# A change to a kernel

A Trainium2 kernel in Tile for eight cores. Each change is traced through the code before it is run; then its result is given, and at the end why.

## The reference

~~~python
import jax, jax.numpy as jnp
from jax import lax
import numpy as np
D_MODEL = 2048
BATCH = 1
SEQ = 1024
DEPTH = 1
CHUNK = 64
EPS = 1e-6
D_A = D_MODEL // 2
A_HEADS = 8
A_DK = D_A // A_HEADS
A_DV = D_A // A_HEADS
D_B = D_MODEL // 2
CONV_W = 3
N_BRANCH = 2
IN_SIZES = (D_A, D_A, D_A, D_A, D_B, D_B, D_B, D_B)
IN_COLS = sum(IN_SIZES)
kernel_name = "hgrn2_shortconv_gated_hybrid"
def rms_norm(x, gain):
    xf = x.astype(jnp.float32)
    y = xf * lax.rsqrt(jnp.mean(xf * xf, axis=-1, keepdims=True) + EPS)
    return (y * gain.astype(jnp.float32)).astype(x.dtype)
def hgrn2_chunkwise(q, log_f, k, v):
    bsz, s, h, dk = q.shape
    dv = v.shape[-1]
    n = s // CHUNK
    q, log_f, k = (t.reshape(bsz, n, CHUNK, h, dk) for t in (q, log_f, k))
    v = v.reshape(bsz, n, CHUNK, h, dv)
    b = jnp.cumsum(log_f, axis=2)
    b_mid = b[:, :, CHUNK // 2 - 1:CHUNK // 2]
    b_last = b[:, :, CHUNK - 1:]
    q_rel = q * jnp.exp(b - b_mid)
    k_rel = k * jnp.exp(b_mid - b)
    scores = jnp.einsum('bnthd,bnshd->bnhts', q_rel, k_rel)
    causal = jnp.tril(jnp.ones((CHUNK, CHUNK), dtype=bool))
    scores = jnp.where(causal, scores, 0.0)
    o_intra = jnp.einsum('bnhts,bnshv->bnthv', scores, v)
    d_state = jnp.einsum('bnshd,bnshv->bnhdv', k * jnp.exp(b_last - b), v)
    decay = jnp.exp(b_last[:, :, 0])
    def step(state, inp):
        ds_c, dec_c = inp
        return dec_c[..., None] * state + ds_c, state
    state0 = jnp.zeros((bsz, h, dk, dv), jnp.float32)
    _, state_before = lax.scan(step, state0, (jnp.moveaxis(d_state, 1, 0), jnp.moveaxis(decay, 1, 0)))
    state_before = jnp.moveaxis(state_before, 0, 1)
    o_inter = jnp.einsum('bnthd,bnhdv->bnthv', q * jnp.exp(b), state_before)
    return (o_intra + o_inter).reshape(bsz, s, h, dv)
def causal_depthwise_conv(u, w, bias):
    s = u.shape[1]
    up = jnp.pad(u, ((0, 0), (CONV_W - 1, 0), (0, 0)))
    y = bias
    for j in range(CONV_W):
        y = y + w[j] * up[:, j:j + s]
    return y
def setup_float32(seed: int = 0) -> dict:
    key = jax.random.key(0)
    ks = jax.random.split(key, 16)
    f32 = jnp.float32
    nrm = lambda k, shape, scale: (jax.random.normal(k, shape, f32) * scale)
    return {
        "x": nrm(ks[0], (BATCH, SEQ, D_MODEL), 1.0),
        "c": nrm(ks[1], (BATCH, D_MODEL), 1.0),
        "w_ada": nrm(ks[2], (DEPTH, D_MODEL, 3 * D_MODEL), D_MODEL ** -0.5),
        "b_ada": nrm(ks[3], (DEPTH, 3 * D_MODEL), 0.02),
        "g_pre": 1.0 + nrm(ks[4], (DEPTH, D_MODEL), 0.02),
        "w_in": nrm(ks[5], (DEPTH, D_MODEL, IN_COLS), D_MODEL ** -0.5),
        "lb_logits": nrm(ks[6], (DEPTH + 1, D_A), 0.1),
        "g_head_a": 1.0 + nrm(ks[7], (DEPTH, A_DV), 0.02),
        "conv_w": nrm(ks[8], (DEPTH, CONV_W, D_B), CONV_W ** -0.5),
        "conv_b": nrm(ks[9], (DEPTH, D_B), 0.02),
        "w_up_a": nrm(ks[10], (DEPTH, D_A, D_MODEL), D_A ** -0.5),
        "w_up_b": nrm(ks[11], (DEPTH, D_B, D_MODEL), D_B ** -0.5),
        "w_merge": nrm(ks[12], (DEPTH, D_MODEL, N_BRANCH * D_MODEL), D_MODEL ** -0.5),
        "b_merge": nrm(ks[13], (DEPTH, N_BRANCH * D_MODEL), 0.02),
        "w_o": nrm(ks[14], (DEPTH, D_MODEL, D_MODEL), D_MODEL ** -0.5),
        "g_post": 1.0 + nrm(ks[15], (DEPTH, D_MODEL), 0.02),
    }
def reference_float32(x, c, w_ada, b_ada, g_pre, w_in, lb_logits, g_head_a, conv_w, conv_b,
              w_up_a, w_up_b, w_merge, b_merge, w_o, g_post):
    bsz, s, _ = x.shape
    split_at = [int(v) for v in np.cumsum(IN_SIZES)[:-1]]
    lb_all = jnp.cumsum(jax.nn.softmax(lb_logits.astype(jnp.float32), axis=0), axis=0)
    c_act = jax.nn.silu(c)
    for l in range(DEPTH):
        mod = jnp.einsum('bd,de->be', c_act, w_ada[l]) + b_ada[l]
        shift, scale, gate = (m[:, None, :] for m in jnp.split(mod, 3, axis=-1))
        h = rms_norm(x, g_pre[l]) * (1.0 + scale) + shift
        proj = jnp.einsum('bsd,de->bse', h, w_in[l])
        q_a, f_a, i_a, z_a, gate_bb, gate_cc, v_b, z_b = jnp.split(proj, split_at, axis=-1)
        lb = lb_all[l]
        f = lb + (1.0 - lb) * jax.nn.sigmoid(f_a.astype(jnp.float32))
        log_f = jnp.log(f)
        k_a = 1.0 - f
        heads = lambda t: t.reshape(bsz, s, A_HEADS, -1)
        o_a = hgrn2_chunkwise(heads(q_a.astype(jnp.float32)), heads(log_f), heads(k_a),
                              heads(i_a.astype(jnp.float32)))
        o_a = rms_norm(o_a, g_head_a[l]).reshape(bsz, s, D_A).astype(x.dtype)
        y_a = o_a * jax.nn.silu(z_a)
        conv_out = causal_depthwise_conv(gate_cc * v_b, conv_w[l], conv_b[l])
        y_b = gate_bb * conv_out * jax.nn.silu(z_b)
        p_a = jnp.einsum('bse,ed->bsd', y_a, w_up_a[l])
        p_b = jnp.einsum('bse,ed->bsd', y_b, w_up_b[l])
        merge = jax.nn.sigmoid(jnp.einsum('bsd,de->bse', h, w_merge[l]) + b_merge[l])
        m_a, m_b = jnp.split(merge, N_BRANCH, axis=-1)
        out = jnp.einsum('bsd,de->bse', m_a * p_a + m_b * p_b, w_o[l])
        x = x + gate * rms_norm(out, g_post[l])
    return x
_drawn_inputs = setup_float32
def setup_float32(seed=0):
    import zlib
    import numpy as np
    out = dict(_drawn_inputs(seed))
    spreads = {}
    factors = {'g_pre': 3.018,
     'lb_logits': 3.998,
     'g_head_a': 64.0,
     'conv_b': 37.842,
     'b_merge': 8.0,
     'g_post': 14.766}
    for name, (base, spread) in spreads.items():
        noise = np.random.default_rng([zlib.crc32(name.encode()), seed]).standard_normal(out[name].shape)
        drawn = base * np.exp(spread * noise) if base else spread * noise
        out[name] = __import__('jax').numpy.asarray(drawn.astype(out[name].dtype))
    for name, factor in factors.items():
        out[name] = (out[name] * factor).astype(out[name].dtype)
    return out
def setup_inputs():
    return {k: jnp.asarray(v).astype(jnp.bfloat16) for k, v in setup_float32(0).items()}
def reference(**inputs):
    out = reference_float32(**{k: v.astype(jnp.float32) for k, v in inputs.items()})
    return jax.tree.map(lambda v: v.astype(jnp.bfloat16), out)
~~~

## The kernel

This version passes the check below.

~~~python
from concourse import mybir
import concourse.bass as bass
from concourse.libnrt import ArmIdentity, get_fabric
from concourse.masks import make_identity
BF = mybir.dt.bfloat16
F32 = mybir.dt.float32
U16 = mybir.dt.uint16
A = mybir.AluOpType
AF = mybir.ActivationFunctionType
G = [list(range(8))]
EPS = 1e-6
D = 2048
KT = 16
def input_shard_spec():
    ax = ("core_a", "core_b", "hbm")
    return {
        "w_up_a": (None, None, ax),
        "w_up_b": (None, None, ax),
        "g_head_a": (None, None),
    }
def kernel(tc, ins, outs):
    nc = tc.nc
    out = outs[0]
    x = ins["x"][0]
    w_ada = ins["w_ada"][0]
    w_in = ins["w_in"][0]
    w_merge = ins["w_merge"][0]
    w_o = ins["w_o"][0]
    pid = nc.sync.partition_id()
    with tc.sbuf_pool(name="sb", bufs=1) as sb, tc.sbuf_pool(name="wk", bufs=1) as wk, \
            tc.psum_pool(name="ps", bufs=1) as pp:
        def slot(i, shape, name, dt=BF):
            return sb.tile(shape, dt, name=name, tag=f"t{i}")
        def big(name, shape=None, dt=F32):
            return pp.tile(shape or [128, 512], dt, name=name, tag="big", bufs=4)
        def tr(name, shape, dt):
            return pp.tile(shape, dt, name=name, tag="tr", bufs=2)
        def sc(name, shape, dt=F32):
            return pp.tile(shape, dt, name=name, tag="sc", bufs=1)
        def ob(name, shape, dt=F32):
            return pp.tile(shape, dt, name=name, tag="ob", bufs=1)
        nosync = mybir.DependencyInfo(mybir.DependencyClass.NoSync, mybir.DependencyReason.DATA)
        sync = mybir.DependencyInfo(mybir.DependencyClass.Sync, mybir.DependencyReason.DATA)
        last = {}
        def keep(key, one):
            if key in last:
                tc.add_manual_dep(one.ins, last[key].ins.name, nosync, reason="issue order")
            last[key] = one
            return one
        def ld(out, in_):
            return keep("ld", nc.sync.dma_start(out=out, in_=in_))
        def ln_exp_tables():
            tc.add_manual_dep(nc.scalar.preload_act_table_set("natural_log_exp_and_others").ins, last["act"].ins.name, nosync,
                              reason="table order")
        def act(*a, **k):
            return keep("act", nc.scalar.activation(*a, **k))
        last["act"] = nc.scalar.preload_act_table_set("natural_log_exp_and_others")
        vec = sb.tile([16, 128], BF, name="vec")
        vecb = sb.tile([16, 128], BF, name="vecb")
        vecc = sb.tile([4, 128], BF, name="vecc")
        xr = [slot(12, [128, D], "xr0"), slot(13, [128, D], "xr1"), slot(14, [128, 512], "xr2"), slot(18, [128, D], "xr3")]
        nc.scalar.dma_start(out=vec[:, :], in_=ins["c"][0].rearrange("(r p) -> r p", p=128))
        for i in range(2):
            ld(xr[i][:], x[128 * i:128 * i + 128, :])
        ld(vecb[:, :], ins["g_pre"][0].rearrange("(r p) -> r p", p=128))
        ada = [slot(j, [128, 4, 512], f"ada{j}") for j in range(3)]
        ada += [slot(3, [128, 2, 512], "ada3"), slot(7, [128, 2, 512], "ada4")]
        ada_v = w_ada.rearrange("(k p) e -> p k e", p=128)
        ld(ada[0][:], ada_v[:, 0:4, bass.ds(pid * 512, 512)])
        ld(vecc[:, :], ins["b_ada"][0][bass.ds(pid * 512, 512)].rearrange("(r p) -> r p", p=128))
        for t, k in ((ada[1], 4), (ada[2], 8), (ada[3], 12), (ada[4], 14)):
            ld(t[:], ada_v[:, k:k + t.shape[1], bass.ds(pid * 512, 512)])
        def ada_k(k):
            return ada[k // 4][:, k % 4, :] if k < 12 else ada[k // 2 - 3][:, k % 2, :]
        for g in range(4):
            ld(xr[2][32 * g:32 * g + 32, :], x[256:512, 512 * g:512 * g + 512][bass.ds(pid * 32, 32), :])
        wm = [slot(8 + j, [128, 4, 2, 256], f"wm{j}") for j in range(4)]
        wm_v = w_merge.rearrange("(k p) (b e) -> p k b e", p=128, b=2)
        def after(load, event):
            tc.add_manual_dep(load.ins, event.ins.name, sync, reason="the exchange takes the DMA engines first")
            return load
        def load_wm(j, b):
            return ld(wm[j][:, :, b, :], wm_v[:, 4 * j:4 * j + 4, b, bass.ds(pid * 256, 256)])
        for j in range(2):
            load_wm(j, 0)
        ident = sb.tile([128, 128], BF, name="ident")
        make_identity(nc, ident[:])
        ones = sb.tile([128, 128], BF, name="ones")
        nc.gpsimd.memset(ones[:], 1.0)
        onef = wk.tile([128, 128], F32, name="onef", tag="b")
        nc.gpsimd.memset(onef[:], 1.0)
        eps = sb.tile([128, 1], F32, name="eps")
        nc.vector.memset(eps[:], EPS)
        pm = sb.tile([128, 128], F32, name="pm")
        nc.gpsimd.memset(pm[:], 0.0)
        for s in (-96, -64, -32, 0, 32, 64, 96):
            nc.gpsimd.affine_select(out=pm[:], in_=pm[:], compare_op=A.not_equal, fill=1.0, base=s,
                                    pattern=[[-1, 128]], channel_multiplier=1)
        pmb = sb.tile([128, 128], BF, name="pmb")
        nc.gpsimd.tensor_copy(pmb[:], pm[:])
        def dv(one):
            return keep("dve", one)
        vps = sc("vps", [128, 16], BF)
        nc.tensor.transpose(vps[:], vec[:], ident[0:16, 0:16])
        Vc = sb.tile([128, 16], F32, name="Vc")
        dv(nc.vector.tensor_copy(Vc[:], vps[:]))
        ce = sb.tile([128, 16], F32, name="ce")
        act(ce[:], Vc[:], AF.Exp, scale=-1.0)
        cd = sb.tile([128, 16], F32, name="cd")
        dv(nc.vector.tensor_scalar(cd[:], ce[:], 1.0, None, A.add))
        cr = sb.tile([128, 16], F32, name="cr")
        dv(nc.vector.reciprocal(cr[:], cd[:]))
        cs = sb.tile([128, 16, 2], BF, name="cs")
        dv(nc.vector.tensor_tensor(cs[:, :, 0], cr[:], Vc[:], A.mult))
        c2 = sb.tile([128, 16], F32, name="c2")
        dv(nc.vector.tensor_tensor(c2[:], cr[:], Vc[:], A.mult))
        dv(nc.vector.tensor_tensor(cs[:, :, 1], c2[:], cs[:, :, 0], A.subtract))
        xT = [big(f"xT{j}", [128, 4, 256], BF) for j in range(4)]
        for i in range(2):
            for k in range(KT):
                nc.tensor.transpose(xT[k // 4][:, k % 4, 128 * i:128 * i + 128], xr[i][:, 128 * k:128 * k + 128], ident[:])
        vpb = tr("vpb", [128, 16], BF)
        nc.tensor.transpose(vpb[:], vecb[:], ident[0:16, 0:16])
        V = sb.tile([128, 16], F32, name="V")
        nc.scalar.copy(V[:], vpb[:])
        facs = sb.tile([128, 32], F32, name="facs")
        nc.gpsimd.memset(facs[:, 0:16], 1.0)
        nc.gpsimd.tensor_copy(facs[:, 16:32], V[:])
        offs = sb.tile([128, 8], F32, name="offs")
        nc.gpsimd.memset(offs[:, 0:4], 0.0)
        nc.gpsimd.memset(offs[:, 4:8], 1.0)
        fac = sb.tile([128, 4], F32, name="fac")
        pool_pid = nc.gpsimd.partition_id()
        nc.gpsimd.tensor_copy(fac[:], facs[:, bass.ds(pool_pid * 4, 4)])
        off = sb.tile([128, 1], F32, name="off")
        nc.gpsimd.tensor_copy(off[:], offs[:, bass.ds(pool_pid, 1)])
        mps = ob("mps", [128, 4])
        def mps_part(lo, hi):
            for k in range(lo, hi):
                for c in range(4):
                    for p in range(2):
                        one = nc.tensor.matmul(mps[:, c:c + 1], ada_k(k)[:, 128 * c:128 * c + 128], cs[:, k, p:p + 1],
                                               start=(k == 0 and c == 0 and p == 0), stop=False, skip_group_check=True)
                        if k == lo and c == 0 and p == 0 and lo:
                            pe(one)
                if k == 0:
                    for c in range(4):
                        nc.tensor.matmul(mps[:, c:c + 1], vecc[:], ident[0:4, c:c + 1], start=False, stop=False,
                                         skip_group_check=True)
            return one
        one = mps_part(0, 1)
        last["pe"] = one
        dg = wk.tile([128, 4, 128], F32, name="dg", tag="lf")
        rps = sc("rps", [128, 449])
        Rt = wk.tile([128, 448], F32, name="Rt", tag="th")
        xR = sb.tile([128, KT, 256], F32, name="xR", tag="ys1")
        ss = [sb.tile([128, 1], F32, name=f"xss{i}") for i in range(4)]
        COL = [0, 128, 256, 384]
        ROWS = [128, 128, 128, 64]
        junks = [slot((15, 16, 17, 16)[i], [128, 512 if i == 2 else D], f"junk{i}") for i in range(4)]
        def sq(i):
            rows = ROWS[i]
            junk = junks[i]
            if i != 1:
                act(junk[0:rows, :], xr[i][0:rows, :], AF.Square, accum_out=ss[i][0:rows, :])
            else:
                dv(nc.vector.scalar_tensor_tensor(junk[0:rows, :], xr[i][0:rows, :], 1.0, xr[i][0:rows, :],
                                                  A.mult, A.mult, accum_out=ss[i][0:rows, :]))
        def rstd(i):
            rstd_a(i)
            rstd_b(i)
        xrs = {}
        def rstd_a(i):
            rows = ROWS[i]
            ln = sb.tile([128, 1], F32, name=f"xln{i}")
            total = ss[i]
            if i == 2:
                total = rps[:, 448:449]
                pe(nc.tensor.matmul(total, pm[:], ss[2][:], start=True, stop=True, skip_group_check=True))
            act(ln[0:rows, :], total[0:rows, :], AF.Ln, scale=1.0 / D, bias=eps[0:rows, :])
            rs = sb.tile([128, 1], F32, name=f"xrs{i}")
            act(rs[0:rows, :], ln[0:rows, :], AF.Exp, scale=-0.5)
            xrs[i] = rs
        def rstd_b(i):
            rstd_dg(i)
            rstd_mm(i)
        dgb = [wk.tile([128, 2, 128], BF, name=f"dgb{i}") for i in range(2)]
        def rstd_dg(i):
            rows, rs = ROWS[i], xrs[i]
            eye = ident[0:rows, 0:rows]
            if i < 2:
                dv(nc.vector.tensor_scalar(dg[0:rows, i, 0:rows], eye, rs[0:rows, 0:1], None, A.mult))
            else:
                hi, lo = (dgb[i - 2][0:rows, j, 0:rows] for j in range(2))
                dv(nc.vector.tensor_scalar(hi, eye, rs[0:rows, 0:1], None, A.mult))
                dv(nc.vector.scalar_tensor_tensor(lo, eye, rs[0:rows, 0:1], hi, A.mult, A.subtract))
        def rstd_mm(i):
            rows = ROWS[i]
            o = rps[:, COL[i]:COL[i] + rows]
            if i < 2:
                pe(nc.tensor.matmul(o, onef[0:rows, :], dg[0:rows, i, 0:rows], start=True, stop=True, skip_group_check=True))
            else:
                for j in range(2):
                    pe(nc.tensor.matmul(o, ones[0:rows, :], dgb[i - 2][0:rows, j, 0:rows], start=(j == 0), stop=(j == 1),
                                        skip_group_check=True))
        def pe(one):
            return keep("pe", one)
        xTo = [tr("xToA", [128, 4, 128], BF), tr("xToB", [128, KT, 64], BF)]
        xRo = [sb.tile([128, KT, 32], F32, name="xRoA", tag="ys0"), slot(15, [128, KT, 64], "xRoB", F32)]
        def own_t(i):
            rows = ROWS[2 + i]
            for k in range(4 if i == 0 else KT):
                pe(nc.tensor.transpose(xTo[i][:, k, :], xr[2 + i][0:rows, 128 * k:128 * k + 128], ident[0:rows, 0:rows]))
        def own_r(i):
            lo, rows = COL[2 + i], ROWS[2 + i]
            dv(nc.vector.tensor_copy(Rt[:, lo:lo + rows], rps[:, lo:lo + rows]))
            if i == 0:
                dv(nc.vector.tensor_tensor(xRo[0][:].rearrange("p (g j) t -> p g j t", g=4),
                                           xTo[0][:].rearrange("p j (g t) -> p g j t", g=4),
                                           Rt[:, lo:lo + 128].rearrange("p (g t) -> p g t", g=4).unsqueeze(2)
                                           .to_broadcast([128, 4, 4, 32]), A.mult))
            else:
                dv(nc.vector.tensor_tensor(xRo[1][:], xTo[1][:],
                                           Rt[:, lo:lo + rows].unsqueeze(1).to_broadcast([128, KT, rows]), A.mult))
        sq(0)
        sq(1)
        rstd(0)
        rstd(1)
        dv(nc.vector.tensor_copy(Rt[:, 0:256], rps[:, 0:256]))
        def xr_part(j):
            dv(nc.vector.tensor_tensor(xR[:, 4 * j:4 * j + 4, :], xT[j][:],
                                       Rt[:, 0:256].unsqueeze(1).to_broadcast([128, 4, 256]), A.mult))
        xs = slot(16, [128, 4, 256], "xs")
        keep("act", nc.scalar.copy(xs[:], xT[3][:]))
        nc.gpsimd.tensor_tensor(xR[:, 12:16, :], xs[:], Rt[:, 0:256].unsqueeze(1).to_broadcast([128, 4, 256]), A.mult)
        for j in range(2):
            xr_part(j)
        one = mps_part(1, KT)
        pe(one)
        mymod = sb.tile([128, 4], F32, name="mymod")
        mod_made = dv(nc.vector.scalar_tensor_tensor(mymod[:], mps[:], off[:, 0:1], fac[:], A.add, A.mult))
        xr_part(2)
        mod = sb.tile([128, 8, 4], F32, name="mod")
        with tc.collective(replica_groups=G, shared_outs=[mod[:]], sems=2) as mc:
            recv, sent = mc.sems
            inc = mc.remote_dma_broadcast_einops(mod[:], mymod[:], remote_sem=recv, repeat="R p f -> S p R f", local_sem=sent)
            mc.wait_inc(recv, inc, acquire=[mod[:]])
        after(load_wm(2, 0), mod_made)
        load_wm(3, 0)
        for j in range(4):
            load_wm(j, 1)
        warm = big("warm")
        def fill(n, w=512):
            for _ in range(n):
                pe(nc.tensor.matmul(warm[:, 0:w], ident[:], ada[2][:, 3, 0:w], start=True, stop=True))
        own_t(0)
        sq(2)
        fill(1, 384)
        rstd_a(2)
        fill(2)
        fill(1, 128)
        modf = mod[:].rearrange("p r f -> p (r f)")
        gs = modf[:, 16:32]
        hT = [sb.tile([128, 8, KT, 32], BF, name=f"hT{q}", tag=f"H{q}") for q in range(4)]
        h0v = hT[0][:].rearrange("p a b c -> p (a b c)").rearrange("p (k t) -> p k t", t=256)
        first = {(b, c): big(f"mps{b}{c}") for b in range(2) for c in range(2)}
        def merge_mm(ps, h, qq, b, ks):
            for k in ks:
                for c in range(2):
                    one = nc.tensor.matmul(ps[b, c][:, 256 * qq:256 * qq + 256], wm[k // 4][:, k % 4, b, 128 * c:128 * c + 128],
                                           hk(2 * h + qq, k), start=(k == 0), stop=(k == KT - 1))
            return one
        def hk(q, k):
            return h0v[:, k, :] if q == 0 else hT[q][:, :, k, :]
        for k in range(KT):
            if k in (1, 5, 8, 10):
                nc.gpsimd.tensor_scalar(h0v[:, k, :], xR[:, k, :], gs[:, k:k + 1], modf[:, k:k + 1], A.mult, A.add)
            elif k in (3, 6, 9, 11, 13):
                act(h0v[:, k, :], xR[:, k, :], AF.Identity, scale=gs[:, k:k + 1], bias=modf[:, k:k + 1])
            else:
                dv(nc.vector.tensor_scalar(h0v[:, k, :], xR[:, k, :], gs[:, k:k + 1], modf[:, k:k + 1], A.mult, A.add))
            if k == 2:
                rstd_dg(2)
                last["pe"] = pe(merge_mm(first, 0, 0, 0, range(0, 3)))
                rstd_mm(2)
            if k == 7:
                own_r(0)
        hown = sb.tile([128, 3, KT, 32], BF, name="hown", tag="xres")
        ht = wk.tile([128, KT, 32], F32, name="ht", tag="bm")
        for eng, lo, hi in ((nc.gpsimd, 8, KT), (nc.vector, 0, 8)):
            ks = slice(lo, hi)
            ht1 = eng.tensor_tensor(ht[:, ks], xRo[0][:, ks], gs[:, ks].unsqueeze(2).to_broadcast([128, hi - lo, 32]), A.mult)
            h_made = eng.tensor_tensor(hown[:, 0, ks], ht[:, ks], modf[:, lo:hi].unsqueeze(2).to_broadcast([128, hi - lo, 32]),
                                       A.add)
            if eng is nc.vector:
                dv(ht1)
                dv(h_made)
        mc.wait_inc(sent, nc.gpsimd.remote_dma_broadcast_local_sem_inc, acquire_for_writing=[mymod[:]], block_collective=True)
        def own_rows():
            own_t(1)
            rstd_mm(3)
            own_r(1)
        def own_h():
            for k in range(KT):
                o, i = hown[:, 1:3, k, :], xRo[1][:, k, :].rearrange("p (q t) -> p q t", q=2)
                if k % 2:
                    act(o, i, AF.Identity, scale=gs[:, k:k + 1], bias=modf[:, k:k + 1])
                else:
                    dv(nc.vector.tensor_scalar(o, i, gs[:, k:k + 1], modf[:, k:k + 1], A.mult, A.add))
        def send_h(qs):
            with tc.collective(replica_groups=G, shared_outs=[hT[q][:] for q in qs], sems=1) as cc:
                (recv,) = cc.sems
                inc = 0
                for q in qs:
                    inc += cc.remote_dma_broadcast_einops(hT[q][:], hown[:, q - 1], remote_sem=recv,
                                                          repeat="R p k t -> S p R k t")
                cc.wait_inc(recv, inc, acquire=[hT[q][:] for q in qs])
        send_h((1,))
        cmask = sb.tile([128, 4, 128], BF, name="cmask")
        nc.gpsimd.memset(cmask[:], 1.0)
        nc.gpsimd.affine_select(out=cmask[:], in_=cmask[:], compare_op=A.is_ge, fill=0.0, base=0,
                                pattern=[[0, 4], [1, 128]], channel_multiplier=-1)
        nc.gpsimd.memset(cmask[0:64, :, 64:128], 0.0)
        smask = sb.tile([128, 512], BF, name="smask")
        nc.gpsimd.memset(smask[:], 1.0)
        nc.gpsimd.memset(smask[:].rearrange("p (c t) -> p c t", t=64)[:, :, 0:1], 0.0)
        at = sb.tile([128, 4, 128], BF, name="at")
        kz = sb.tile([128, 4, 2, 128], BF, name="kz")
        nc.gpsimd.memset(at[:], 0.0)
        nc.gpsimd.memset(kz[:], 0.0)
        u = sb.tile([128, 2 + 1024], BF, name="u")
        nc.gpsimd.memset(u[:, 0:2], 0.0)
        SEG = [1, 2, 5, 6, 0, 3, 4, 7]
        w_in_v = w_in.rearrange("(k p) e -> p k e", p=128)
        win = {}
        def load_win(n):
            s = SEG[n]
            win[s] = slot((n + 4) % 8, [128, KT, 128], f"win{s}")
            for j in range(2):
                ks = slice(8 * j, 8 * j + 8)
                ld(win[s][:, ks], w_in_v[:, ks, bass.ds(pid * 128 + s * 1024, 128)])
        for q in range(2):
            one = ld(xr[3][32 * q:32 * q + 32, :], x[256 * (q + 2):256 * (q + 3), :][bass.ds(pid * 32, 32), :])
            if q == 0:
                after(one, h_made)
        vec2 = sb.tile([11, 128], BF, name="vec2")
        ld(vec2[0:2, :], ins["lb_logits"][:, bass.ds(pid * 128, 128)])
        ld(vec2[2:3, :], ins["g_head_a"][:, :])
        ld(vec2[3:6, :], ins["conv_w"][0][:, bass.ds(pid * 128, 128)])
        ld(vec2[6:7, :], ins["conv_b"][:, bass.ds(pid * 128, 128)])
        bm_src = ins["b_merge"][0].rearrange("(b c) -> b c", b=2)
        for b in range(2):
            ld(vec2[7 + 2 * b:9 + 2 * b, :], bm_src[b][bass.ds(pid * 256, 256)].rearrange("(r p) -> r p", p=128))
        for n in range(8):
            load_win(n)
        wg = [slot(18 + j, [128, 8, 256], f"wg{j}") for j in range(2)]
        for j in range(2):
            ld(wg[j][:], ada_v[:, 8 * j:8 * j + 8, bass.ds(pid * 256 + 4096, 256)])
        wu = [slot(12, [128, 8, 256], "wua"), slot(13, [128, 8, 256], "wub")]
        for b, nm in enumerate(("w_up_a", "w_up_b")):
            ld(wu[b][:], ins[nm][0].rearrange("(k p) e -> p k e", p=128))
        bg = sb.tile([128, 256], BF, name="bg")
        ld(bg[:], ins["b_ada"][:, bass.ds(pid * 256 + 4096, 256)].to_broadcast([128, 256]))
        gpo = sb.tile([128, 256], BF, name="gpo")
        ld(gpo[:], ins["g_post"][:, bass.ds(pid * 256, 256)].to_broadcast([128, 256]))
        xres = sb.tile([128, 4, 512], BF, name="xres", tag="xres")
        xq = x.rearrange("(q r) c -> r q c", q=4)
        for g in range(4):
            ld(xres[32 * g:32 * g + 32, :, :], xq[bass.ds(pid * 32, 32), :, 512 * g:512 * g + 512])
        wo_slots = [14, 16, 17, 19, 15, 18, 4, 5, 6, 7, 0, 1, 2, 3, 8, 9]
        wo = []
        def load_wo(lo, hi):
            for k in range(lo, hi):
                t = slot(wo_slots[k], [128, D], f"wo{k}")
                ld(t[:], w_o[128 * k:128 * k + 128, :])
                wo.append(t)
        ys = [sb.tile([128, 8, 2, 512], BF, name=f"ys{h}", tag=f"ys{h}") for h in range(2)]
        Sst = [sb.tile([128, 128], F32, name=f"S{i}") for i in range(2)]
        def proj(h, s, name):
            ps = big(f"{name}{h}")
            for qq in range(2):
                for k in range(KT):
                    nc.tensor.matmul(ps[:, 256 * qq:256 * qq + 256], win[s][:, k, :], hk(2 * h + qq, k),
                                     start=(k == 0), stop=(k == KT - 1))
            return ps
        def w5(name, dt=F32, tag=None):
            return wk.tile([128, 512], dt, name=name, tag=tag or name)
        def c3(ap):
            return ap.rearrange("p (c t) -> p c t", t=64)
        def merge(h, hooks={}):
            ps = {(b, c): big(f"mps{b}{c}") for b in range(2) for c in range(2)} if h else first
            for qq in range(2):
                for b in range(2):
                    one = merge_mm(ps, h, qq, b, range(0 if h or qq or b else 3, KT))
                    if (qq, b) in hooks:
                        hooks[qq, b](one)
                    if qq == 1:
                        for c in range(2):
                            t = wk.tile([128, 512], BF, name=f"mg{h}{b}{c}")
                            yield t, ps[b, c], b, c
        mg = {}
        def merge_tanh(h, t, ps, b, c):
            act(t[:], ps[:], AF.Tanh, scale=0.5, bias=bmh[:, 2 * b + c:2 * b + c + 1])
            mg[h, b, c] = t
        def half(h, hook=None):
            fps = proj(h, 1, "f")
            th = w5("th")
            act(th[:], fps[:], AF.Tanh, scale=0.5)
            ln_exp_tables()
            ips = proj(h, 2, "i")
            if hook is not None:
                hook()
            lf = w5("lf")
            act(lf[:], th[:], AF.Ln, scale=h1[:, 0:1], bias=h2[:, 0:1])
            iT = w5("iT", BF)
            nc.scalar.copy(iT[:], ips[:])
            b = w5("b")
            nc.vector.tensor_tensor_scan(b[:], smask[:], lf[:], 0.0, A.mult, A.add)
            kk = w5("kk")
            nc.vector.tensor_scalar(kk[:], th[:], nh1[:, 0:1], h1[:, 0:1], A.mult, A.add)
            bm = w5("bm")
            nc.vector.tensor_tensor(c3(bm[:]), c3(b[:]), c3(b[:])[:, :, 31:32].to_broadcast([128, 8, 64]), A.subtract)
            bl = w5("bl")
            nc.vector.tensor_tensor(c3(bl[:]), c3(b[:])[:, :, 63:64].to_broadcast([128, 8, 64]), c3(b[:]), A.subtract)
            E4 = bl
            act(E4[:], bl[:], AF.Exp)
            E2 = w5("E2", tag="lf")
            act(E2[:], bm[:], AF.Exp, scale=-1.0)
            E1 = bm
            act(E1[:], bm[:], AF.Exp)
            E3 = b
            act(E3[:], b[:], AF.Exp)
            ko = w5("ko", BF)
            nc.vector.tensor_tensor(ko[:], kk[:], E4[:], A.mult)
            kr = w5("kr", BF)
            nc.vector.tensor_tensor(kr[:], kk[:], E2[:], A.mult)
            cps = proj(h, 5, "cc")
            cc_ = w5("cc_", tag="cv")
            nc.scalar.copy(cc_[:], cps[:])
            vt = tr("vt", [128, 4, 128], BF)
            for p in range(4):
                nc.tensor.transpose(vt[:, p, :], iT[:, 128 * p:128 * p + 128], ident[:])
            v = wk.tile([128, 4, 128], BF, name="v")
            nc.vector.tensor_copy(v[:], vt[:])
            vbp = proj(h, 6, "vb")
            o0 = 2 + 512 * h
            nc.vector.tensor_tensor(u[:, o0:o0 + 512], vbp[:], cc_[:], A.mult)
            kt_ = tr("kt_", [128, 4, 128], BF)
            for p in range(4):
                nc.tensor.transpose(kt_[:, p, :], ko[:, 128 * p:128 * p + 128], ident[:])
            nc.vector.tensor_copy(kz[0:64, :, 0, :], kt_[0:64])
            nc.vector.tensor_copy(kz[64:128, :, 1, :], kt_[64:128])
            cv = w5("cv")
            nc.scalar.activation(cv[:], u[:, o0:o0 + 512], AF.Identity, scale=cw[:, 2:3], bias=cw[:, 3:4])
            cv1 = cv
            nc.vector.scalar_tensor_tensor(cv1[:], u[:, o0 - 1:o0 + 511], cw[:, 1:2], cv[:], A.mult, A.add)
            cv2 = cv
            nc.vector.scalar_tensor_tensor(cv2[:], u[:, o0 - 2:o0 + 510], cw[:, 0:1], cv1[:], A.mult, A.add)
            qps = proj(h, 0, "q")
            qr = w5("qr", BF)
            nc.vector.tensor_tensor(qr[:], qps[:], E1[:], A.mult)
            qi = w5("qi", BF)
            nc.vector.tensor_tensor(qi[:], qps[:], E3[:], A.mult)
            Sb = wk.tile([128, 8, 128], BF, name="Sb")
            if h == 0:
                nc.vector.memset(Sst[0][:], 0.0)
            for g2 in range(2):
                ds = tr(f"ds{g2}", [128, 4, 128], F32)
                for c in range(4):
                    p = 2 * g2 + c // 2
                    nc.tensor.matmul(ds[:, c, :], kz[:, p, c % 2, :], v[:, p, :], start=True, stop=True)
                for c in range(4):
                    n = 4 * g2 + c
                    cur, nxt = Sst[n % 2], Sst[(n + 1) % 2]
                    if not (h == 0 and n == 0):
                        nc.scalar.copy(Sb[:, n, :], cur[:])
                    nc.vector.scalar_tensor_tensor(nxt[:], cur[:], E3[:, 64 * n + 63:64 * n + 64], ds[:, c, :], A.mult, A.add)
            zps = proj(h, 3, "z")
            tz = w5("tz")
            act(tz[:], zps[:], AF.Tanh, scale=0.5)
            zs = tz
            nc.vector.scalar_tensor_tensor(zs[:], tz[:], 1.0, zps[:], A.add, A.mult)
            scp = sc("scp", [128, 4, 128])
            for p in range(4):
                nc.tensor.matmul(scp[:, p, :], kr[:, 128 * p:128 * p + 128], qr[:, 128 * p:128 * p + 128], start=True, stop=True)
            nc.vector.copy_predicated(at[:], cmask[:].bitcast(U16), scp[:])
            bps = proj(h, 4, "bb")
            cb = cv2
            nc.vector.tensor_tensor(cb[:], bps[:], cv2[:], A.mult)
            op = ob("op", [128, 512])
            for p in range(4):
                first = h == 0 and p == 0
                nc.tensor.matmul(op[:, 128 * p:128 * p + 128], v[:, p, :], at[:, p, :], start=True, stop=False,
                                 skip_group_check=True)
                for e in range(2):
                    n = 2 * p + e
                    if first and e == 0:
                        continue
                    nc.tensor.matmul(op[:, 64 * n:64 * n + 64], Sb[:, n, :], qi[:, 64 * n:64 * n + 64], start=False,
                                     stop=True, skip_group_check=True)
            o2 = w5("o2", BF, tag="iT")
            nc.scalar.activation(o2[:], op[:], AF.Square)
            zbp = proj(h, 7, "zb")
            y = wk.tile([128, 2, 512], BF, name="y")
            tzb = w5("tzb")
            act(tzb[:], zbp[:], AF.Tanh, scale=0.5)
            ssp = sc("ssp", [128, 512])
            nc.tensor.matmul(ssp[:], ones[:], o2[:], start=True, stop=True)
            ln_exp_tables()
            ln = w5("rs")
            act(ln[:], ssp[:], AF.Ln, scale=1.0 / 128, bias=eps[:, 0:1])
            zbs = tzb
            nc.vector.scalar_tensor_tensor(zbs[:], tzb[:], 1.0, zbp[:], A.add, A.mult)
            rs = ln
            act(rs[:], ln[:], AF.Exp, scale=-0.5)
            nc.vector.tensor_tensor(y[:, 1, :], cb[:], zbs[:], A.mult)
            on = rs
            nc.vector.scalar_tensor_tensor(on[:], op[:], gh[:, 0:1], rs[:], A.mult, A.mult)
            nc.vector.tensor_tensor(y[:, 0, :], on[:], zs[:], A.mult)
            with tc.collective(replica_groups=G, shared_outs=[ys[h][:]], sems=1) as cc:
                (recv,) = cc.sems
                inc = cc.remote_dma_broadcast_einops(ys[h][:], y[:], remote_sem=recv, repeat="R p b t -> S p R b t")
                cc.wait_inc(recv, inc, acquire=[ys[h][:]])
        V2 = sb.tile([128, 11], F32, name="V2")
        bmh = sb.tile([128, 4], F32, name="bmh")
        def channel_vectors(mm):
            last["pe"] = mm
            vps2 = ob("vps2", [128, 11], BF)
            pe(nc.tensor.transpose(vps2[:], vec2[:], ident[0:11, 0:11]))
            rstd_dg(3)
            dv(nc.vector.tensor_copy(V2[:], vps2[:]))
            dv(nc.vector.tensor_scalar(bmh[:], V2[:, 7:11], 0.5, None, A.mult))
            own_rows()
        for i, one in enumerate(merge(0, {(0, 1): lambda mm: (sq(3), rstd_a(3)), (1, 0): channel_vectors})):
            merge_tanh(0, *one)
            if i == 1:
                own_h()
                send_h((2, 3))
        lbd = sb.tile([128, 1], F32, name="lbd")
        dv(nc.vector.tensor_tensor(lbd[:], V2[:, 0:1], V2[:, 1:2], A.subtract))
        lbt = sb.tile([128, 1], F32, name="lbt")
        act(lbt[:], lbd[:], AF.Tanh, scale=0.5)
        h1 = sb.tile([128, 1], F32, name="h1")
        dv(nc.vector.tensor_scalar(h1[:], lbt[:], -0.25, 0.25, A.mult, A.add))
        nh1 = sb.tile([128, 1], F32, name="nh1")
        dv(nc.vector.tensor_scalar(nh1[:], lbt[:], 0.25, -0.25, A.mult, A.add))
        h2 = sb.tile([128, 1], F32, name="h2")
        dv(nc.vector.tensor_scalar(h2[:], lbt[:], 0.25, 0.75, A.mult, A.add))
        gh = sb.tile([128, 1], F32, name="gh")
        dv(nc.vector.tensor_scalar(gh[:], V2[:, 2:3], 0.5, None, A.mult))
        cw = sb.tile([128, 4], F32, name="cw")
        dv(nc.vector.tensor_scalar(cw[:], V2[:, 3:7], 0.5, None, A.mult))
        half(0)
        csb = wk.tile([128, KT, 32], BF, name="csb", tag="qr")
        nc.vector.tensor_copy(csb[:], cs[:, :, 0:1].to_broadcast([128, KT, 32]))
        gps = big("gps", [128, 256])
        for k in range(KT):
            g = k % 4
            nc.tensor.matmul(gps[32 * g:32 * g + 32, :], csb[:, k, :], wg[k // 8][:, k % 8, :], start=(k < 4), stop=(k >= 12),
                             tile_position=(0, 32 * g))
        ghi = wk.tile([128, 256], BF, name="ghi", tag="kk")
        nc.scalar.copy(ghi[:], gps[:])
        glo = wk.tile([128, 256], BF, name="glo", tag="qi")
        nc.vector.tensor_tensor(glo[:], gps[:], ghi[:], A.subtract)
        gp = sb.tile([128, 512], BF, name="gp")
        def gate2():
            gpt = big("gpt", [128, 256])
            nc.tensor.matmul(gpt[:], pmb[:], ghi[:], start=True, stop=False)
            nc.tensor.matmul(gpt[:], pmb[:], glo[:], start=False, stop=True)
            ga = wk.tile([128, 256], F32, name="ga", tag="tz")
            nc.vector.tensor_tensor(ga[:], gpt[:], bg[:], A.add)
            gb = wk.tile([128, 256], BF, name="gb", tag="tzb")
            nc.vector.scalar_tensor_tensor(gb[:], ga[:], 0.5, gpo[:], A.mult, A.mult)
            gall = slot(18, [128, 8, 256], "gall")
            with tc.collective(replica_groups=G, shared_outs=[gall[:]], sems=1) as cc:
                (recv,) = cc.sems
                inc = cc.remote_dma_broadcast_einops(gall[:], gb[:], remote_sem=recv, repeat="R p f -> S p R f")
                cc.wait_inc(recv, inc, acquire=[gall[:]])
            gallf = gall[:].rearrange("p r f -> p (r f)")
            for g in range(4):
                nc.vector.tensor_copy(gp[32 * g:32 * g + 32, :], gallf[32 * g:32 * g + 32, 512 * g:512 * g + 512])
        load_wo(0, 5)
        half(1, gate2)
        load_wo(5, 14)
        for one in merge(1):
            merge_tanh(1, *one)
        load_wo(14, 16)
        rr = [sb.tile([128, 8, 2, 32], BF, name=f"rr{q}") for q in range(4)]
        for h in range(2):
            for qq in range(2):
                q = 2 * h + qq
                mt = wk.tile([128, 8, 2, 32], BF, name="mt", tag=("qr", "qi", "y", "Sb")[q])
                for c in range(2):
                    part = []
                    for b in range(2):
                        ps = big("ups", [128, 256])
                        for k in range(8):
                            nc.tensor.matmul(ps[:], wu[b][:, k, 128 * c:128 * c + 128], ys[h][:, k, b, 256 * qq:256 * qq + 256],
                                             start=(k == 0), stop=(k == 7))
                        t = wk.tile([128, 256], F32, name=f"pp{b}", tag=("kk", "bl")[b])
                        nc.vector.scalar_tensor_tensor(t[:], mg[h, b, c][:, 256 * qq:256 * qq + 256], 1.0, ps[:], A.add, A.mult)
                        part.append(t)
                    nc.vector.tensor_tensor(mt[:, :, c, :], part[0][:].rearrange("p (s t) -> p s t", t=32),
                                            part[1][:].rearrange("p (s t) -> p s t", t=32), A.add)
                with tc.collective(replica_groups=G, shared_outs=[rr[q][:]], sems=1) as cc:
                    (recv,) = cc.sems
                    inc = cc.remote_dma_broadcast_einops(rr[q][:], mt[:], remote_sem=recv, rearrange="R p S c t -> S p R c t")
                    cc.wait_inc(recv, inc, acquire=[rr[q][:]])
        ln_exp_tables()
        place = {ArmIdentity(k, n=128).logical: ArmIdentity(k, n=128).pa for k in range(128)}
        fabric = get_fabric()
        def twin(i):
            return pieces[i][3] < 512 and pieces[i][2] == 0
        def to_first():
            for arm in tc.SwitchCoreId([mybir.EngineType.Pool, mybir.EngineType.SP], n=128):
                rank = arm.logical % 8
                first = place[arm.logical - rank]
                def mask(pa_):
                    return fabric.get_dma_mask(pa_.rid, int(pa_.se_id), first.rid, int(first.se_id))
                def engines(pa_):
                    return bin(mask(pa_)).count("1")
                if rank == 0:
                    cc.wait_entry_barrier(synchronizes=[])
                for i, (rv, q, lo, n) in enumerate(pieces):
                    if rank != 0:
                        cc.remote_dma(rv[:, rank, :], rv[:, 0, :], remote_sem=cc.sems[i], pid=first.pnc,
                                      routing_id=first.rid, dma_engine_mask=mask(arm.pa),
                                      local_sem=cc.sems[6] if twin(i) else None)
                    else:
                        cc.wait_inc(cc.sems[i], sum(engines(place[arm.logical + r]) for r in range(1, 8)),
                                    acquire=[rv[:, 1:8, :]])
                        for g in range(4):
                            cols = slice(512 * g + lo, 512 * g + lo + n)
                            nc.sync.dma_start(out=out[0, 256 * q:256 * q + 256, cols].rearrange("(r t) c -> t r c", t=32),
                                              in_=rv[32 * g:32 * g + 32, :, :])
                if rank != 0:
                    firsts = [p[0][:, 0, :] for i, p in enumerate(pieces) if twin(i)]
                    cc.wait_inc(cc.sems[6], len(firsts) * engines(arm.pa), acquire_for_writing=firsts, block_collective=True)
        def wproj(q, ps, lo, hi, c0, n):
            for k in range(lo, hi):
                for g in range(4):
                    one = nc.tensor.matmul(ps[32 * g:32 * g + 32, :], rr[q][:, k // 2, k % 2, :],
                                           wo[k][:, 512 * g + c0:512 * g + c0 + n],
                                           start=(k == 0), stop=(k == KT - 1), tile_position=(0, 32 * g))
                    if k == lo and g == 0:
                        keep("w", one)
            last["w"] = one
            return one
        def fv(one):
            return keep("fin", one)
        def gather(q, pg, ps, c0):
            n = ps.shape[-1]
            jk = wk.tile([128, n], BF, name="jk", tag="iT")
            ss = wk.tile([128, 1], F32, name="oss", tag=f"oss{c0}")
            act(jk[:], ps[:], AF.Square, accum_out=ss[:])
            sums = [(pm, ss)]
            if q < 3:
                hi = wk.tile([128, 1], BF, name="osh")
                fv(nc.vector.tensor_copy(hi[:], ss[:]))
                lo = wk.tile([128, 1], BF, name="osl")
                fv(nc.vector.tensor_tensor(lo[:], ss[:], hi[:], A.subtract))
                sums = [(pmb, hi), (pmb, lo)]
            fv(nc.vector.tensor_tensor(pg[:, c0:c0 + n], ps[:], gp[:, c0:c0 + n], A.mult))
            return sums
        def total(parts):
            tot = sc("tot", [128, 1])
            for i, (ones_, ss) in enumerate(parts):
                keep("w", nc.tensor.matmul(tot[:], ones_[:], ss[:], start=(i == 0), stop=(i == len(parts) - 1)))
            return tot
        def finish(q, pg, tot):
            ln = wk.tile([128, 1], F32, name="oln")
            act(ln[:], tot[:], AF.Ln, scale=0.25 / D, bias=eps[:, 0:1])
            rs = wk.tile([128, 1], F32, name="ors")
            act(rs[:], ln[:], AF.Exp, scale=-0.5)
            for rv, of, lo, n in pieces:
                if of == q:
                    fv(nc.vector.scalar_tensor_tensor(rv[:, 0, :], pg[:, lo:lo + n], rs[:, 0:1], xres[:, q, lo:lo + n],
                                                      A.mult, A.add))
        rvs = [sb.tile([128, 8, 512 if i < 2 else 256], BF, name=f"rv{i}", tag=("H0", "H1", "H2", "H3", "ys0", "ys1")[i])
               for i in range(6)]
        pieces = [(rvs[0], 0, 0, 512), (rvs[1], 1, 0, 512)]
        pieces += [(rvs[2 + i], 2 + i // 2, 256 * (i % 2), 256) for i in range(4)]
        with tc.collective(replica_groups=G, shared_outs=[rv[:] for rv in rvs], sems=7) as cc:
            held = None
            for q in range(4):
                pg = w5("pg", tag=("th", "lf")[q % 2])
                parts = []
                for c0, n in ((0, 512),) if q < 3 else ((0, 384), (384, 128)):
                    cut = 6 if q < 3 else 8
                    ps = big("wps", [128, n])
                    if held is not None and c0 == 0:
                        wproj(q, ps, 0, cut, c0, n)
                        tot = total(held[2])
                        wproj(q, ps, cut, KT, c0, n)
                        finish(*held[:2], tot)
                    else:
                        wproj(q, ps, 0, KT, c0, n)
                    parts += gather(q, pg, ps, c0)
                held = (q, pg, parts)
            finish(*held[:2], total(parts))
            to_first()
~~~

## The check

Each version is built for the chip and then run in the instruction-level simulator with its race detector on. The run must end, and the outputs must be finite and agree with the reference within bounds. A version can fail by a data race, a semaphore race, a deadlock, NaN or inf, wrong values, a read of memory that it has not written, or a refusal by the build. The simulator fills memory that was never written with NaN and refuses most reads of bytes that still belong to an earlier tile. Tile gives a tile its slot at its first write; tiles of one tag take their slots in the order in which the code first writes them, while other ready work may be reordered; a deadlock over slots is found when the kernel is built.

## Change 1, to the kernel above

~~~diff
--- before.py
+++ after.py
@@ -374,7 +374,8 @@
                 t = slot(wo_slots[k], [128, D], f"wo{k}")
                 ld(t[:], w_o[128 * k:128 * k + 128, :])
                 wo.append(t)
-        ys = [sb.tile([128, 8, 2, 512], BF, name=f"ys{h}", tag=f"ys{h}") for h in range(2)]
+        ys = []
+        hxs = sb.tile([128, 2, KT, 256], BF, name="hxs", tag="ys1")
         Sst = [sb.tile([128, 128], F32, name=f"S{i}") for i in range(2)]
         def proj(h, s, name):
             ps = big(f"{name}{h}")
@@ -383,6 +384,13 @@
                     nc.tensor.matmul(ps[:, 256 * qq:256 * qq + 256], win[s][:, k, :], hk(2 * h + qq, k),
                                      start=(k == 0), stop=(k == KT - 1))
             return ps
+        def tokens(h, p, k):
+            q, j = 2 * h + p // 2, p % 2
+            return h0v[:, k, 128 * j:128 * j + 128] if q == 0 else hx[q][:, k, 128 * j:128 * j + 128]
+        hx = {}
+        def relayout(q):
+            hx[q] = hxs[:, (q + 1) % 2]
+            nc.gpsimd.tensor_copy(hx[q].rearrange("p k (r t) -> p r k t", t=32), hT[q][:])
         def w5(name, dt=F32, tag=None):
             return wk.tile([128, 512], dt, name=name, tag=tag or name)
         def c3(ap):
@@ -407,13 +415,17 @@
             th = w5("th")
             act(th[:], fps[:], AF.Tanh, scale=0.5)
             ln_exp_tables()
-            ips = proj(h, 2, "i")
+            ips = big(f"i{h}")
+            for p in range(4):
+                for k in range(KT):
+                    nc.tensor.matmul(ips[:, 128 * p:128 * p + 128], tokens(h, p, k), win[2][:, k, :],
+                                     start=(k == 0), stop=(k == KT - 1))
             if hook is not None:
                 hook()
             lf = w5("lf")
             act(lf[:], th[:], AF.Ln, scale=h1[:, 0:1], bias=h2[:, 0:1])
-            iT = w5("iT", BF)
-            nc.scalar.copy(iT[:], ips[:])
+            v = wk.tile([128, 4, 128], BF, name="v")
+            nc.scalar.copy(v[:].rearrange("p a b -> p (a b)"), ips[:])
             b = w5("b")
             nc.vector.tensor_tensor_scan(b[:], smask[:], lf[:], 0.0, A.mult, A.add)
             kk = w5("kk")
@@ -437,11 +449,6 @@
             cps = proj(h, 5, "cc")
             cc_ = w5("cc_", tag="cv")
             nc.scalar.copy(cc_[:], cps[:])
-            vt = tr("vt", [128, 4, 128], BF)
-            for p in range(4):
-                nc.tensor.transpose(vt[:, p, :], iT[:, 128 * p:128 * p + 128], ident[:])
-            v = wk.tile([128, 4, 128], BF, name="v")
-            nc.vector.tensor_copy(v[:], vt[:])
             vbp = proj(h, 6, "vb")
             o0 = 2 + 512 * h
             nc.vector.tensor_tensor(u[:, o0:o0 + 512], vbp[:], cc_[:], A.mult)
@@ -517,6 +524,7 @@
             on = rs
             nc.vector.scalar_tensor_tensor(on[:], op[:], gh[:, 0:1], rs[:], A.mult, A.mult)
             nc.vector.tensor_tensor(y[:, 0, :], on[:], zs[:], A.mult)
+            ys.append(sb.tile([128, 8, 2, 512], BF, name=f"ys{h}", tag=f"ys{h}"))
             with tc.collective(replica_groups=G, shared_outs=[ys[h][:]], sems=1) as cc:
                 (recv,) = cc.sems
                 inc = cc.remote_dma_broadcast_einops(ys[h][:], y[:], remote_sem=recv, repeat="R p b t -> S p R b t")
@@ -531,11 +539,13 @@
             dv(nc.vector.tensor_copy(V2[:], vps2[:]))
             dv(nc.vector.tensor_scalar(bmh[:], V2[:, 7:11], 0.5, None, A.mult))
             own_rows()
+        relayout(1)
         for i, one in enumerate(merge(0, {(0, 1): lambda mm: (sq(3), rstd_a(3)), (1, 0): channel_vectors})):
             merge_tanh(0, *one)
             if i == 1:
                 own_h()
                 send_h((2, 3))
+        relayout(2)
         lbd = sb.tile([128, 1], F32, name="lbd")
         dv(nc.vector.tensor_tensor(lbd[:], V2[:, 0:1], V2[:, 1:2], A.subtract))
         lbt = sb.tile([128, 1], F32, name="lbt")
@@ -551,6 +561,7 @@
         cw = sb.tile([128, 4], F32, name="cw")
         dv(nc.vector.tensor_scalar(cw[:], V2[:, 3:7], 0.5, None, A.mult))
         half(0)
+        relayout(3)
         csb = wk.tile([128, KT, 32], BF, name="csb", tag="qr")
         nc.vector.tensor_copy(csb[:], cs[:, :, 0:1].to_broadcast([128, KT, 32]))
         gps = big("gps", [128, 256])
~~~

### Trace

1. The hunks in order.
   - The list `ys` starts empty. A new `hxs` [128, 2, 16, 256] BF takes tag `ys1`.
   - New helpers: `tokens(h, p, k)`, dict `hx`, and `relayout(q)`, a GpSimd copy from `hT[q]` into half of `hxs`.
   - In `half`, `ips` is now a `big` tile filled by 64 matmuls with the tokens as the stationary operand. `iT` is gone, and `v` is written by a ScalarE copy.
   - The four transposes into `vt` (tag `tr`) and the VectorE copy into `v` are removed.
   - `ys[h]` is created just before its collective.
   - `relayout(1)` comes before merge(0), `relayout(2)` after it, and `relayout(3)` after `half(0)`.

2. Size and order on tag `ys1`.
   - `xR` is 16·256·4 = 16384 bytes per partition. `hxs` is 2·16·256·2 = 16384, `ys1` is 8·2·512·2 = 16384, and `rv5` is 8·256·2 = 4096. The slot does not grow.
   - First writes run `xR`, `hxs` (in `relayout(1)`), `ys1` (collective of `half(1)`), `rv5`.
   - Had `ys[1]` been asked for early, its place would still come from its first write, and the append agrees with that order.
   - The last readers of `xR` are the `h0v` operations for k = 0..15, all traced before `relayout(1)`. None of them needs `hxs`, so no cycle forms here.

3. Indices of `relayout`. `hxs[:, (q + 1) % 2]` gives half 0 for q=1, half 1 for q=2 and half 0 for q=3.
   - The output view `"p k (r t) -> p r k t"` with t=32 is [128, 8, 16, 32], the shape of `hT[q]`.
   - Element (r, k, t) lands at column k·256 + 32r + t. The old moving operand `hT[q][:, :, k, :]` walked r then t, so token order inside a quarter is unchanged.
   - Both sides are SBUF bf16. The Trainium skill's GPSIMD page bars that engine only from PSUM, and each Q7 core stays on its own 16 partitions, so consecutive Pool instructions exchange nothing across cores through this copy.

4. Who writes `hT[q]` before the copy reads it?
   - `send_h((1,))` ends with `cc.wait_inc(recv, inc, acquire=[hT[q][:] for q in qs])` and is traced before `relayout(1)`.
   - `send_h((2, 3))` is traced inside merge(0) at i == 1, before `relayout(2)` and `relayout(3)`. `merge` yields four times for h=0, so i reaches 1 and the call happens.
   - Can Pool stall on `relayout(1)` ahead of the second send and lock the cores? The copy needs `hT[1]` from all cores, and each core sends that earlier without needing any later instruction. The wait always ends.
   - `relayout(2)` likewise follows the send it depends on.

5. `tokens` by hand.
   - h=0: p=0,1 gives q=0, read as `h0v[:, k, 0:128]` and `[128:256]`. p=2,3 gives q=1 and `hx[1]`.
   - h=1: p=0,1 gives q=2 and `hx[2]`; p=2,3 gives q=3 and `hx[3]`.
   - All three dict entries are made before use: 1 and 2 before `half(0)`, 3 between the halves. q=0 never consults the dict.

6. Is `hxs` half 0 overwritten while `half(0)` still reads `hx[1]`?
   - The last such reads are p=3, k=0..15 in `half(0)`. `relayout(3)` is traced afterwards and touches the same tile, so Tile records a write after read and makes Pool wait for those matmuls.
   - Half 1, holding `hx[2]`, is disjoint. The p=2,3 matmuls of `half(1)` depend on the new copy.

7. The new matmul. `tokens(...)` is [128 model rows, 128 tokens] and `win[2][:, k, :]` is [128 rows, 128 channels].
   - The result is tokens on partitions and channels on columns 128p..128p+127, in fp32, filling one 2 KiB bank.
   - The removed path made iT [channel, token] and transposed each 128-token block, which gives the same [token, p, channel].
   - Rounding is one fp32-to-bf16 conversion either way, since the transpose moved bf16 values.
   - `win[2]` exists because `SEG` contains 2.

8. Accumulation flags: p=0 opens with start at k=0 and stops at k=15, then p=1 starts.
   - By the Trainium skill's PSUM page, a start clears the bank's bits but no data. When p=1 clears them, p=0 has no more adds to make, so its columns keep their sums.
   - The same holds at p=2 and p=3. Groups are issued one after another on TensorE, which completes matmuls in program order.

9. `v` and its readers. The ScalarE copy reads [128, 512] fp32 and writes the flattened [128, 4, 128] bf16 in SBUF, a legal direction for that engine.
   - It covers all 512 columns, so `ds` and `op` read only written bytes.
   - `v` is now written earlier in `half(1)`. Does that meet readers in `half(0)`? The `op` matmuls of `half(0)` precede the `half(1)` matmuls in the code and need nothing from it, so the new tile waits on their release and gets it.

10. Removed waits and slots.
   - Without `vt`, the `tr` order becomes `vpb`, `xToA`, `xToB`, `kt_`, `ds0`, `ds1`, and so on, over two slots. Each is released by its own reader: `kt_` by the two `kz` copies, `ds0` by the four state updates.
   - Tag `iT` is now first written by `o2` (512 bf16), then later by `jk`. Nothing else reads `iT`.
   - `big` keeps its order f, i, (gpt), cc. `i1` is complete before gate2's tile is asked for, and its release is a ScalarE copy that needs nothing from gate2.

11. Can a faster core write `ys1` into a slower core's memory while `hxs` is still being read there?
   - The write is inside `tc.collective(..., shared_outs=[ys[h][:]])`, which declares the tile on every core. The barrier body is not printed.
   - The same declaration guards `rv0`..`rv3` over the H tags, whose `hT` tiles are read until merge(1), and `gall` over `wg0`, so it covers live predecessors.
   - Locally, `y`, which is sent, depends on `op`, hence on `v`, hence on all `ips` matmuls of `half(1)`. `hxs` is released without needing the collective, so no cycle appears.

12. Weighing. Indices, token order, flags and tag order all come out consistent, and each reuse has a traced dependency. The riskiest new access is the remote fill of `ys1` over `hxs`. It is closed by `shared_outs=[ys[h][:]]`, after the last reads of `hx[2]` and `hx[3]`. The forecast is that the version runs and agrees with the reference.

Verdict before the run: it passes the check (chance of passing: 88 in 100).

### Result

The version passed the check.

## Why change 1 passed

A near version gave wrong values:

~~~text
AssertionError: relative error 5.386302e-01 > 2e-2
assert 0.5386301644217393 < 0.02
~~~

From that version to this one:

~~~diff
--- before.py
+++ after.py
@@ -547,5 +547,4 @@
                 send_h((2, 3))
         relayout(2)
-        relayout(3)
         lbd = sb.tile([128, 1], F32, name="lbd")
         dv(nc.vector.tensor_tensor(lbd[:], V2[:, 0:1], V2[:, 1:2], A.subtract))
@@ -563,4 +562,5 @@
         dv(nc.vector.tensor_scalar(cw[:], V2[:, 3:7], 0.5, None, A.mult))
         half(0)
+        relayout(3)
         csb = wk.tile([128, KT, 32], BF, name="csb", tag="qr")
         nc.vector.tensor_copy(csb[:], cs[:, :, 0:1].to_broadcast([128, KT, 32]))
~~~

The weakest place is `hxs`, which holds three quarters in two halves. `hx[q] = hxs[:, (q + 1) % 2]` puts quarter 1 and quarter 3 both in half 0. `half(0)` reads `hx[1]` through `tokens(0, p, k)` for p = 2, 3; `half(1)` reads `hx[3]` for its p = 2, 3.

In this version `relayout(3)` stands after `half(0)`. The copy is then traced after the last matmul that reads `hx[1]`, so Tile records a write after read and Pool waits for it.

The near version called `relayout(3)` directly after `relayout(2)`, before `half(0)`. In trace order half 0 then held quarter 3 when `half(0)` read it as `hx[1]`: `v` for tokens 256 to 511 was built from tokens 768 to 1023. Every access was ordered and every byte written, so no race or stale read was reported, only finite wrong values: "relative error 5.386302e-01 > 2e-2". The moved call is the only difference between the two versions.

The deciding rule is that Tile keeps the traced order of conflicting accesses to a tile, so that order must put the reuse of a half after its last reader. The arrival of `hT[3]` is covered by `acquire=`: `wait_inc` executes nothing by default, and the later copy that reads the buffer waits for the count.

The trace in hindsight. Step 6 decided it: it names half 0, the readers of `hx[1]` and the later `relayout(3)`, the line the near version lacks in that place.

Step 4 holds too: "Can Pool stall on `relayout(1)` ahead of the second send" is closed with "The wait always ends", because each core sends its part of `hT[1]` before that copy. The numbers recount: `hxs` 16384 bytes, `xR` 16384, `rv5` 4096, 64 matmuls into `ips`.

Step 11 rested on the barrier body, which is not printed, and argued from other tiles; the pass settles it in the simulator only. No run on a chip is shown.

To carry over. When one buffer's parts are reused by index modulo, list each part's writes and reads in traced order and check that every refill is called after the last read of the earlier content.
